# A change to a kernel

A Trainium2 kernel in raw Bass. Each change is traced through the code before it is run; then its result is given, and at the end why.

## The inputs

From the reference program:

~~~python
D_MODEL = 1024
BATCH = 1
SEQ = 512
DEPTH = 2
DEC_BATCH = 8
DEC_SEQ = 8
PAST_LEN = 512
PAGE_SIZE = 128
N_MIXERS = 2
N_NSA_LAYERS = (DEPTH + 1) // 2
N_GDN_LAYERS = DEPTH // 2
NSA_HEAD_DIM = 64
NSA_HEADS = D_MODEL // NSA_HEAD_DIM
NSA_KV_GROUPS = 4
NSA_Q_WIDTH = NSA_HEADS * NSA_HEAD_DIM
NSA_KV_WIDTH = NSA_KV_GROUPS * NSA_HEAD_DIM
NSA_N_KV = 6
NSA_CACHED = 4
NSA_IN = NSA_Q_WIDTH + NSA_N_KV * NSA_KV_WIDTH + 3 * NSA_HEADS
CMP_BLOCK = 32
CMP_STRIDE = 16
SEL_BLOCK = 64
SEL_TOP_N = 8
WINDOW = 512
NSA_Q_BLOCK = 64
FORCE_BONUS = 1e4
REL_BUCKETS = 32
REL_MAX_DIST = 128
GDN_HEAD_K = 128
GDN_HEAD_V = 128
GDN_QK_HEADS = D_MODEL // GDN_HEAD_K
GDN_V_HEADS = 2 * GDN_QK_HEADS
GDN_QK_W = GDN_QK_HEADS * GDN_HEAD_K
GDN_V_W = GDN_V_HEADS * GDN_HEAD_V
GDN_CONV = 4
GDN_CONV_CH = 2 * GDN_QK_W + GDN_V_W
GDN_IN = GDN_CONV_CH + GDN_V_W + 2 * GDN_V_HEADS
GDN_CHUNK = 64
FFN_HIDDEN = 4 * D_MODEL
RMS_EPS = 1e-6
NEG_INF = -1e30
~~~

The reference program's inputs, by name, type and shape:

~~~text
x_prompt: float32 [1, 512, 1024]
x_sample: float32 [8, 8, 1024]
cache_kv: float32 [1, 40, 128, 4, 4, 64]
cache_win: float32 [1, 8, 512, 2, 4, 64]
state_ssm: float32 [1, 8, 16, 128, 128]
state_conv: float32 [1, 8, 3, 4096]
page_table: int32 [8, 4]
rel_bias: float32 [32, 16]
norm_mix: float32 [2, 1024]
norm_ffn: float32 [2, 1024]
norm_final: float32 [1024]
nsa_w_in: float32 [1, 1024, 2608]
nsa_w_out: float32 [1, 1024, 1024]
nsa_cmp_w1: float32 [1, 2, 32, 64, 64]
nsa_cmp_w2: float32 [1, 2, 64, 64]
nsa_cmp_pe: float32 [1, 2, 32, 64]
gdn_w_in: float32 [1, 1024, 6176]
gdn_conv_w: float32 [1, 4, 4096]
gdn_a_log: float32 [1, 16]
gdn_dt_bias: float32 [1, 16]
gdn_norm_w: float32 [1, 128]
gdn_w_out: float32 [1, 2048, 1024]
ffn_w1: float32 [2, 1024, 4096]
ffn_w2: float32 [2, 4096, 1024]
~~~

## The kernel

This version passes the check below. Parts that the changes do not touch are left out, as marked.

~~~python
from contextlib import ExitStack
import numpy as np
import concourse.bass as bass
from concourse import mybir
F32 = mybir.dt.float32
I32 = mybir.dt.int32
ALU = mybir.AluOpType
ACT = mybir.ActivationFunctionType
AX = mybir.AxisListType.X
D = 1024
KD = D // 128
TP = 512
NSEQ, TD = 8, 8
TS = NSEQ * TD
T = TP + TS
PT = TP // 128
# ... lines 17 to 26 left out
GH, GV = 8, 16
# ... lines 28 to 75 left out
CONST = constants()
CCOL, _at = {}, 0
for _k, _v in CONST.items():
    CCOL[_k] = (_at, _at + _v.shape[1])
# ... lines 80 to 86 left out
def release_semaphores(S, keep=()):
# ... lines 88 to 90 left out
    S.nc.all_engine_barrier(sem_only=True)
    S.held = kept
def keep_busy(S, times, bank, at=0):
    n = (512 - at) // 32
    for _ in range(times):
        S.nc.tensor.matmul(S.ps[:, bank, at:at + 32 * n], S.ones[:], S.ones[:, 0:32].unsqueeze(1).broadcast_to([128, n, 32]),
                           start=True, stop=True, skip_group_check=True)
# ... lines 98 to 104 left out
        self.product = S.sem(f"{name}_product")
# ... lines 106 to 113 left out
        self.S, self.kslots = S, kslots
# ... lines 115 to 120 left out
def dense_prefetch(sp, S, nxt, prev=None):
# ... lines 122 to 151 left out
def dense_products(pe, S, d, moving, scaled=None, between=None):
# ... lines 153 to 183 left out
        for it in range(iters):
# ... lines 185 to 195 left out
def dense_chunks(eng, S, d, emit, after=None, ready=None):
# ... lines 197 to 221 left out
        self.index = index
# ... lines 223 to 226 left out
        self.scaled = S.sem(f"{name}_scaled")
def norm_scalar(act, S, n, arrived=None):
# ... lines 229 to 241 left out
def norm_vector(dve, S, n, between=None):
# ... lines 243 to 262 left out
        S.pages_in = S.sem("pages_in")
        self.squared, self.added, self.summed = S.sem("x_squared"), S.sem("x_added"), S.sem("x_summed")
        self.weighted = S.sem("x_weighted")
        self.mean, self.root, self.rstd = S.sem("x_mean"), S.sem("x_root"), S.sem("x_rstd")
# ... lines 267 to 342 left out
def nsa_in_stage(S):
    nc = S.nc
    NS = NSEQ + 1
    STR = PAST // CST
# ... lines 347 to 349 left out
    sem = S.sem
# ... lines 351 to 357 left out
    late = [sem(f"cmp_pages3_{q}") for q in ("sp", "pool")]
    prompt_in, product, bias_set = sem("cmp_prompt_in"), sem("cmp_product"), sem("cmp_bias_set")
# ... lines 360 to 362 left out
        sb = lambda name, shape: ctx.enter_context(nc.sbuf_tensor(name, shape, F32))
# ... lines 364 to 366 left out
        shifted, total = sb("cmp_shifted", [128, NS * STR + 8]), sb("cmp_total", [128, NS * STR + 8])
# ... lines 368 to 592 left out
def prompt_attention_stage(S):
    nc = S.nc
    NJ = PT * 4
    with ExitStack() as ctx:
        sb = lambda name, shape: ctx.enter_context(nc.sbuf_tensor(name, shape, F32))
# ... lines 598 to 611 left out
        sem = S.sem
        vt_mm, vt_out, consts, neg_set = sem("pa_vt_mm"), sem("pa_vt_out"), sem("pa_consts"), sem("pa_neg_set")
        score, biased, maxed, exped = sem("pa_score"), sem("pa_biased"), sem("pa_maxed"), sem("pa_exped")
        fac_step, fac_set, scaled = sem("pa_fac_step"), sem("pa_fac_set"), sem("pa_scaled")
# ... lines 616 to 619 left out
        S.keys_in, S.rows_in, S.blocks_in = ([sem(f"da_{k}_in{b}") for b in range(KV_BUFFERS)] for k in ("keys", "rows", "blocks"))
# ... lines 621 to 631 left out
        slot, at = {}, 0
# ... lines 633 to 640 left out
        chunk_no, at = {}, 0
# ... lines 642 to 814 left out
            v.tensor_scalar(cneg[:], S.c("cmp_mask"), -NEG, NEG, ALU.mult, ALU.add).then_inc(neg_set, 1)
# ... lines 816 to 924 left out
def decode_attention_stage(S):
    nc = S.nc
    WINDOWS = [(0, 1), (1, 1), (0, 0), (1, 0)] + [(n, br) for n in range(2, NSEQ) for br in (1, 0)]
    NW = len(WINDOWS)
    last = {n: max(w for w in range(NW) if WINDOWS[w][0] == n) for n in range(NSEQ)}
    with ExitStack() as ctx:
        sb = lambda name, shape: ctx.enter_context(nc.sbuf_tensor(name, shape, F32))
        sem = S.sem
# ... lines 933 to 939 left out
        cst = sb("dcst", [128, 3, NSEQ])
# ... lines 941 to 950 left out
        centered, cexp, normal, ct_mm, ct_out = (sem(f"da_{k}") for k in ("centered", "cexp", "normal", "ct_mm", "ct_out"))
# ... lines 952 to 1244 left out
        self.product = S.sem(f"{name}_product")
# ... lines 1246 to 1249 left out
        self.kind, self.part, self.index, self.units = kind, part, index, units
class Ended:
    def __init__(self, product, c11, c22, c21, c12, u3_set, blocks=4):
        self.product, self.blocks = product, blocks
        self.read = {1: c11, 5: c12, 6: u3_set, 4: c21}
        self.c22, self.c21, self.c12 = c22, c21, c12
# ... lines 1256 to 1286 left out
        sem = lambda name: S.sem(f"final_{name}")
        self.squared, self.added, self.weighted = sem("squared"), sem("added"), sem("weighted")
        self.summed, self.mean, self.root, self.rstd = sem("summed"), sem("mean"), sem("root"), sem("rstd")
        self.diagonal, self.spread, self.copied = sem("diagonal"), sem("spread"), sem("copied")
        self.halves = sem("halves")
        self.scaled, self.scaled_last, self.out = sem("scaled"), sem("scaled_last"), sem("y_out")
# ... lines 1293 to 1324 left out
def final_tensor(pe, S, f, c12):
    nc = S.nc
    pe.wait_ge(c12, 23)
    def total(c):
# ... lines 1329 to 1378 left out
def mlp_stage(S, layer, index, nxt, block, prev, xn_free):
    nc = S.nc
    d = S.dense[f"mlp{layer}"]
    sem = lambda name: S.sem(f"mlp{layer}_{name}")
# ... lines 1383 to 1389 left out
    with ExitStack() as ctx:
        sb = lambda name, shape: ctx.enter_context(nc.sbuf_tensor(f"{name}{layer}", shape, F32))
# ... lines 1392 to 1395 left out
        prod = sb("prod", [128, 2, 2, T])
# ... lines 1397 to 1400 left out
        squared, sq_added, mean_mm, mean, root, rstd = (sem(k) for k in ("squared", "sq_added", "mean_mm", "mean", "root", "rstd"))
        w_summed, p1_read, u2_set, u3_set = sem("w_summed"), sem("p1_read"), sem("u2_set"), sem("u3_set")
        c11_up, c11_down, c22, c21, c12 = sem("c11_up"), sem("c11_down"), sem("c22"), sem("c21"), sem("c12")
        normal, hidden, x_added = sem("normal"), sem("hidden"), sem("x_added")
# ... lines 1405 to 1656 left out
def add_seven_stage(S, name, pairs, q, nxt, room=None, back=None, block=None):
    nc = S.nc
    d = S.dense[name]
    sem = lambda k: S.sem(f"{name}_{k}")
# ... lines 1661 to 1663 left out
    with ExitStack() as ctx:
        sb = lambda k, shape: ctx.enter_context(nc.sbuf_tensor(f"{name}_{k}", shape, F32))
# ... lines 1666 to 1673 left out
        c11, c22, c21, c12, x_added, x_back = (sem(k) for k in ("c11", "c22", "c21", "c12", "x_added", "x_back"))
# ... lines 1675 to 1680 left out
        def moving(p, pair):
            at = q[:, pair // q.shape[2], pair % q.shape[2]]
# ... lines 1683 to 1741 left out
        def _(pool):
            g = nc.gpsimd
            def sum_weights(n):
# ... lines 1745 to 1749 left out
                at = 4 * per * n
# ... lines 1751 to 1774 left out
        def _(dve):
# ... lines 1776 to 1784 left out
            for n in range(4):
# ... lines 1786 to 1804 left out
                v.tensor_tensor(x21, x21, e, ALU.add).then_inc(c21, 1)
                after(3)
                x12 = S.x[:, m, HT:T]
                v.tensor_tensor(x12, x12, c, ALU.add).then_inc(c12, 1)
            dve.wait_ge(c12, 4)
        return Ended(d.product, c11, c22, c21, c12, u3_set), (d.product, 21 + order(3).index(6) + 1)
def gdn_in_stage(S):
# ... lines 1812 to 1814 left out
    sem = lambda name: S.sem(f"gi_{name}")
    NB = 16
    NT = PT + 1
    PRE = 3 + TP + NSEQ * (TD + 3)
    CV = PRE - 3
    GATE_MM, TURN, SUMS, PAIRS = 1, 2, 5, 6
    ORDER = ((0, 0), (0, 1), (0, 2), (0, 3), (1, 0), (1, 1), (1, 2), (1, 3), (2, 0), (2, 1), (3, 0), (3, 1),
             (2, 2), (2, 3), (3, 2), (3, 3))
    head_of = lambda n, m: 8 * ORDER[n][0] + 2 * ORDER[n][1] + m
    with ExitStack() as ctx:
        sb = lambda name, shape: ctx.enter_context(nc.sbuf_tensor(f"gi_{name}", shape, F32))
        hist, convw = sb("hist", [128, 32, 24]), sb("convw", [128, 128])
        last3 = sb("last3", [128, 32, 3])
        x_sum = [*(S.shared[:].rearrange("p (s a t) -> p s a t", s=3, a=4)[:, s] for s in range(3)), sb("x_sum", [128, 4, HT])[:]]
# ... lines 1829 to 1836 stand in the diff
        ab = sb("ab", [128, NT, 2 * GV])
        w0, w1 = sb("w0", [128, NT, GV]), sb("w1", [128, NT, GV])
        gseq = sb("gseq", [TS, NSEQ, GV])
        spare = S.x[:].rearrange("p k t -> p (k t)")
        pre = spare[:, 0:4 * PRE].rearrange("p (c t) -> p c t", c=4)
        cv = spare[:, 4 * PRE:6 * PRE].rearrange("p (c t) -> p c t", c=2)
        ab_row = spare[0:2 * GV, 6 * PRE:6 * PRE + T]
        xq = S.xn[:].rearrange("p (a m) (h t) -> p a (m h) t", m=2, h=2)
# ... lines 1845 to 1848 left out
        squared, sq_added, mean_mm, root, rstd = (sem(k) for k in ("squared", "sq_added", "mean_mm", "root", "rstd"))
        w_summed, p1_read, p5_read, p6_read = sem("w_summed"), sem("p1_read"), sem("p5_read"), sem("p6_read")
        u2_set, u3_set, c11, c22, c21, c12 = (sem(k) for k in ("u2_set", "u3_set", "c11", "c22", "c21", "c12"))
        normal, last_set, last_seen = sem("normal"), sem("last_set"), sem("last_out")
        tap0, conv1, conv, silu = sem("tap0"), sem("conv1"), sem("conv"), sem("silu")
# ... lines 1854 to 1860 stand in the diff
            slot, s2 = unit % SLOTS, unit % 2
# ... lines 1862 to 1864 left out
        def moving(p, pair):
            return {1: xq[:, pair, 0], 2: xq[:, pair, 2], 3: xq[:, pair, 3], 5: x_sum[0][:, pair],
# ... lines 1867 to 1876 stand in the diff
                dense_prefetch(sp, S, d)
            sp.dma_start(abw[:], S.dram["gdn_ab_w"]).then_inc(loaded, 16)
            sp.dma_start(params[:, 0, :], S.dram["gdn_a_log"].broadcast_to([128, GV])).then_inc(loaded, 16)
            sp.dma_start(params[:, 1, :], S.dram["gdn_dt_bias"].broadcast_to([128, GV])).then_inc(loaded, 16)
            sp.dma_start(hist[:], S.dram["conv_hist"]).then_inc(loaded, 16)
            sp.dma_start(convw[:], S.dram["conv_w"]).then_inc(loaded, 16)
            sp.dma_start(S.gnormw[:], S.dram["gdn_norm_w"]).then_inc(loaded, 16)
            sp.dma_start(S.x_dram[:], S.x[:].rearrange("p k t -> p (k t)")).then_inc(spilled, 16)
            def conv_out(hg, first, last, blocks_done):
                sp.wait_ge(last_set, 2 * blocks_done)
                rows, at = S.out["conv"][hg][:, first:last], slice(8 * hg + first, 8 * hg + last)
                sp.dma_start(rows[:, :, 0:3], last3[:, at, :]).then_inc(last_seen, 16)
                sp.dma_start(rows[:, :, 3:27], hist[:, at, :]).then_inc(last_seen, 16)
            for u in range(SLOTS, NB):
# ... lines 1891 to 1894 left out
                if u == 13:
                    conv_out(1, 0, 8, 8)
            for u in range(SLOTS):
                sp.wait_ge(d.product, 7 * (NB - SLOTS + u + 1))
                sp.dma_start(S.ring[:, u], z.weights[u]).then_inc(z.loaded[u], 16)
                if u == 0:
                    conv_out(2, 0, 4, 10)
                    conv_out(3, 0, 4, 12)
                if u == 2:
# ... lines 1904 to 1911 stand in the diff
            def after_block(n):
                b, e_ = (S.ps[:, 4 * ((n + 1) % 2) + k, :] for k in (1, 3))
                if n >= 1:
                    pe.wait_ge(u3_set, min(n, NB))
                    pe.wait_ge(c21, min(n, NB))
# ... lines 1917 to 1936 left out
                if n == SUMS:
                    pe.wait_ge(gate, 11)
                    for i in range(NT):
                        r = 128 if i < PT else TS
                        upto, after = (S.c("incl"), S.c("after")) if i < PT else (S.c("incl_seq"), S.c("after_seq"))
# ... lines 1942 to 1959 left out
            def unit_sums(e):
                pe.wait_ge(square, e + 1)
                for half, k in enumerate(sum_banks(e)):
                    mm = nc.tensor.matmul(S.ps[:, k, 0:HT], S.ones[:], root_of(e)[:, half * HT:half * HT + HT], start=True, stop=True)
                mm.then_inc(sum_mm, 1)
# ... lines 1965 to 1975 left out
            for n in range(NB):
                base = 4 * (n % 2)
                pe.wait_ge(d.loaded[n % SLOTS], 16 * (n // SLOTS + 1))
                for p in PRODUCTS:
                    if n >= 2:
                        if p == 1:
                            pe.wait_ge(c11, n - 1)
                        elif p == 5:
                            pe.wait_ge(c12, n - 1)
                        elif p == 6:
                            pe.wait_ge(u3_set, n - 1)
                        elif p == 4:
                            pe.wait_ge(c21, n - 1)
# ... lines 1989 to 2004 left out
                    for pair in range(4):
                        if n == 0 and p == 1:
                            pe.wait_ge(weighted, pair + 1)
                        mm = nc.tensor.matmul(S.ps[:, base + BANK[p], 0:HT], stationary(p, n, pair), moving(p, pair),
# ... lines 2009 to 2022 stand in the diff
            for k in range(1, KD, 2):
                a_.activation(S.xn[:, k], S.x[:, k], ACT.Copy, scale=S.normw[:, 2 * KD + k:2 * KD + k + 1]).then_inc(weighted_odd, 1)
# ... lines 2025 to 2030 stand in the diff
                    act.wait_ge(silu, 4 * (n - 1) + 2 * m + 2)
                h = head_of(n, m)
# ... lines 2033 to 2039 stand in the diff
                              cv[:, m, TP + 3:].rearrange("p (n t) -> p n t", t=TD + 3)[:, :, 0:TD], ACT.Silu).then_inc(silu, 1)
            def unit_square(e):
# ... lines 2042 to 2051 stand in the diff
                act.wait_ge(silu, 4 * n + 2 * m + 2)
                a_.activation(root_of(e), S.gq[:, c], ACT.Square).then_inc(square, 1)
            def unit_roots(e):
                act.wait_ge(sum_mm, e + 1)
                if e + 2 == TURN:
                    act.wait_ge(gate, 2)
                for half, k in enumerate(sum_banks(e)):
                    a_.activation(root_of(e)[:, half * HT:half * HT + HT], S.ps[:, k, 0:HT], ACT.Sqrt,
                                  bias=S.eps[:]).then_inc(unit_root, 1)
            for n in range(NB + 4):
                base = 4 * (n % 2)
                if n == 1:
                    act.wait_ge(mean_mm, 1)
# ... lines 2065 to 2071 stand in the diff
                    if n:
                        act.wait_ge(u3_set, n)
                    a_.activation(p1[:], S.ps[:, base, 0:HT], ACT.Copy).then_inc(p1_read, 1)
                if n == SUMS + 1:
                    act.wait_ge(cumsum_mm, 1)
                    for at, dst in ((0, S.upto), (80, S.rest)):
                        a_.activation(dst[:, 0:PT, :], S.ps[:, base + 1, HT + at:HT + at + 64].rearrange("p (i h) -> p i h", h=GV),
                                      ACT.Exp).then_inc(lut, 1)
                        a_.activation(dst[0:TS, PT, :], S.ps[0:TS, base + 1, HT + at + 64:HT + at + 80], ACT.Exp).then_inc(lut, 1)
                    a_.activation(S.pairw[:], S.gdec[:], ACT.Exp).then_inc(decay_set, 1)
                    a_.activation(S.total[:], S.ps[:, base + 3, HT:HT + 64].rearrange("p (i h) -> p i h", h=GV),
                                  ACT.Exp).then_inc(lut, 1)
                    a_.activation(S.total_seq[:], S.ps[:, base + 3, HT + 64:HT + 192].rearrange("p (n h) -> p n h", h=GV),
                                  ACT.Exp).then_inc(lut, 1)
                if n < NB:
                    act.wait_ge(d.product, 7 * n + STEP[5])
                    if n:
# ... lines 2089 to 2095 stand in the diff
                        act.wait_ge(u2_set, n)
# ... lines 2097 to 2101 left out
                if n == 4:
                    act.wait_ge(gate, 6)
# ... lines 2104 to 2126 stand in the diff
            g = nc.gpsimd
# ... lines 2128 to 2139 left out
            def normalise(n):
                at = 2 * (n % 2)
                p = pre[:, at:at + 2]
                seqs = lambda a: a.rearrange("p c (n t) -> p c n t", t=TD + 3)
                if n == 0:
                    pool.wait_ge(rstd, 1)
# ... lines 2146 to 2149 left out
                    g.memset(pre[:, :, 0:3], 0.0).then_inc(zeroed, 1)
                    pool.wait_ge(loaded, 96)
                if n >= 2:
                    pool.wait_ge(conv, 2 * n - 2)
# ... lines 2154 to 2170 stand in the diff
            sum_weights(0)
# ... lines 2172 to 2177 left out
            for n in range(1, NB + 1):
                normalise(n - 1)
# ... lines 2180 to 2188 stand in the diff
            for k in range(0, KD, 2):
                v.tensor_scalar(S.xn[:, k], S.x[:, k], S.normw[:, 2 * KD + k:2 * KD + k + 1], None, ALU.mult).then_inc(weighted, 1)
# ... lines 2191 to 2198 left out
            def convolve(n, m):
                c, h = 2 * n + m, head_of(n, m)
                p = pre[:, 2 * (n % 2) + m]
                dve.wait_ge(normal, 3 * n + 3)
                dve.wait_ge(tap0, c + 1)
                tap = lambda t: convw[:, 4 * h + t:4 * h + t + 1]
                c_ = cv[:, m, 0:CV]
                for t in range(1, 4):
                    if t > 1:
# ... lines 2208 to 2213 stand in the diff
                tile = roots[e % 2]
                v.reciprocal(tile, tile).then_inc(unit_rstd, 1)
                dve.wait_ge(unit_rstd, e + 1)
                v.scalar_tensor_tensor(out=S.gq[:, c], in0=S.gq[:, c], scalar=unit_scale(e),
                                       in1=tile, op0=ALU.mult, op1=ALU.mult).then_inc(unit, 1)
# ... lines 2219 to 2224 left out
            for n in range(NB + 4):
# ... lines 2226 to 2228 left out
                if n == 1:
                    dve.wait_ge(root, 2)
                    v.reciprocal(S.rstd[:, 1], root_tile).then_inc(rstd, 1)
                    dve.wait_ge(rstd, 1)
                if n == GATE_MM + 1:
                    dve.wait_ge(gate_mm, 1)
                    for half in range(2):
                        v.tensor_tensor(ab_row[:, half * HT:half * HT + HT], S.ps[0:2 * GV, base + 1 + 2 * half, 0:HT],
                                        S.rstd[0:2 * GV, 1, half * HT:half * HT + HT], ALU.mult).then_inc(gate_row, 1)
# ... lines 2238 to 2257 left out
                if n == PAIRS + 1:
                    dve.wait_ge(pair_mm, 1)
                    dve.wait_ge(unit_root, 2 * (PAIRS - 2) + 1)
                    by_head = lambda a: a.rearrange("p (i h) -> p i h", h=GV)
                    w, ws = S.pairw[:, 0:PT, :], S.pairw[0:TS, PT, :]
# ... lines 2263 to 2265 left out
                    v.tensor_tensor(w, w, by_head(S.ps[:, base + 1, HT + 80:HT + 144]), ALU.mult).then_inc(pair_set, 1)
# ... lines 2267 to 2273 stand in the diff
                    dve.wait_ge(p6_read, n + 1)
# ... lines 2275 to 2281 stand in the diff
                    if n:
                        dve.wait_ge(c21, n)
# ... lines 2284 to 2286 left out
                    if n:
                        dve.wait_ge(normal, 3 * n)
                    v.tensor_tensor(prod[:, 1, HT:T], u3[:], p5[:], ALU.add).then_inc(c22, 1)
                    after(4)
                    v.tensor_tensor(prod[:, 1, 0:HT], u3[:], e_, ALU.add).then_inc(c21, 1)
                    after(3)
                    dve.wait_ge(u2_set, n + 1)
# ... lines 2294 to 2308 stand in the diff
    return 128 ** -0.5 if e % 4 < 2 else 1.0
class Counted:
    def __init__(self, S, name, steps):
        self.order = {e: {step: i + 1 for i, step in enumerate(names)} for e, names in steps.items()}
        self.sem = {e: S.sem(f"{name}_{e}") for e in steps}
# ... lines 2314 to 2327 left out
def wait_step(eng, c, e, job, step=None):
    n = len(c.order[e])
    k = 0 if step is None else c.order[e][step]
    eng.wait_ge(c.sem[e], job * n + (n + k))
# ... lines 2332 to 2339 left out
def seq_total(S, hg, j):
    return S.total_seq[:, :, bass.ds(hg * 4 + j, 1)].broadcast_to([128, NSEQ, 128])
def gdn_stage(S):
    nc = S.nc
    zd, out_d = S.dense["gdn_z"], S.dense["gdn_out"]
# ... lines 2345 to 2351 stand in the diff
        tiles = sb("gdn_tiles", [128, 2, len(names), 4, 128])
        buf = [{k: tiles[:, p, n] for n, k in enumerate(names)} for p in range(2)]
        wide = [{k: b[k].rearrange("p j t -> p (j t)") for k in names} for b in buf]
        inverse = tiles[:, :, names.index("tt")]
        turned = lambda b, rows: wide[b]["t"][0:rows, 256:512].rearrange("p (j t) -> p j t", j=4)
        pair = lambda b, rows: compact(buf[b]["kdec"], rows)
# ... lines 2358 to 2364 left out
        NQ = Counted(S, "gdn_norm_seq", NORM_STEPS)
        xn_ready, z_out, gated = sem("gdn_xn_ready"), sem("gdn_z_out"), sem("gdn_gated")
        upper_zero = sem("gdn_upper_zero")
        late_inverse, late_unit = sem("gdn_late_inverse"), sem("gdn_late_unit")
        state_out, seq_in, seq_out = sem("gdn_state_out"), sem("gdn_seq_in"), sem("gdn_seq_out")
        S.seq_stored = (seq_out, 64)
        zm_zero, zm_k, zm_q, zm_used = sem("gdn_zm_zero"), sem("gdn_zm_k"), sem("gdn_zm_q"), sem("gdn_zm_used")
        seq_decayed, ue_set, ue_used, seq_mm, seq_add = (
            sem(f"gdn_{x}") for x in ("seq_decayed", "ue_set", "ue_used", "seq_mm", "seq_add"))
# ... lines 2374 to 2394 left out
        def _(sp):
            for hg in range(4):
# ... lines 2397 to 2400 left out
                sp.dma_start(S.out["state"][hg], state[:]).then_inc(state_out, 16)
# ... lines 2402 to 2407 left out
                    sp.dma_start(S.ring[:, u % SLOTS], nxt.weights[unit]).then_inc(nxt.loaded[u % SLOTS], 16)
# ... lines 2409 to 2414 stand in the diff
            g = nc.gpsimd
            def g_rows(c, b, i, job, hg, pr):
# ... lines 2417 to 2419 left out
                mask = S.c("incl_seq" if c is Q else "incl")[0:rows, 0:rows].unsqueeze(1).broadcast_to([rows, 4, rows])
                done(g.tensor_tensor(flat(buf[b]["t"], rows).rearrange("p (j t) -> p j t", j=4), mask,
                                     S.gdec[0:rows, i, 4 * hg:4 * hg + 4].unsqueeze(2).broadcast_to([rows, 4, rows]),
# ... lines 2423 to 2456 left out
            def last_gate():
                for m in N:
                    wait_step(pool, m, "act", 7, "out")
                for c in range(3):
                    pool.wait_ge(z_out, 13 + c)
                    o = S.gq[:, 28 + c, 0:TP]
                    g.tensor_tensor(o, o, zs[:, c, 0:TP], ALU.mult).then_inc(gated, 1)
                wait_step(pool, NQ, "act", 3, "out")
                o = S.gq[:, 28:31, TP:T]
                g.tensor_tensor(o, o, zs[:, 0:3, TP:T], ALU.mult).then_inc(gated, 1)
# ... lines 2467 to 2474 left out
            for hg in range(4):
                qkv = S.gq[:, 8 * hg:8 * hg + 8]
                for pr in range(3):
# ... lines 2478 to 2482 left out
                    for c, b, i, job in jobs(hg, pr):
# ... lines 2484 to 2491 stand in the diff
                    nh, np_ = (hg, pr + 1) if pr < 2 else (hg + 1, 0)
# ... lines 2493 to 2502 left out
        def _(pe):
            ident = S.c("ident")
            def tile_products(c, b, i, job, hg, pr, qkv):
# ... lines 2506 to 2515 left out
                if hg == 3 and pr == 0:
                    pe.wait_ge(late_unit, LATE)
# ... lines 2518 to 2659 left out
            def z_products(hg):
                for c in range(4):
                    n = 4 * hg + c
# ... lines 2663 to 2669 stand in the diff
                                wait_step(pe, C[1], "vec", hg * 2 + 2)
                            elif c == 1:
# ... lines 2672 to 2683 left out
            for hg in range(4):
# ... lines 2685 to 2689 left out
                for pr in range(2):
# ... lines 2691 to 2696 left out
                    first, second = [tile_back(c, b, i, job, norms_before(hg, pr)) for c, b, i, job in jobs(hg, pr)]
# ... lines 2698 to 2757 left out
        def _(act):
# ... lines 2759 to 2819 left out
            def silu_z(hg, c):
# ... lines 2821 to 2827 stand in the diff
            for hg in range(4):
# ... lines 2829 to 2866 left out
        def _(dve):
# ... lines 2868 to 2924 left out
                    yield
# ... lines 2926 to 2932 stand in the diff
                r = slice(TS, 128) if n is NQ else slice(0, 128)
# ... lines 2934 to 2942 left out
                wait_step(dve, n, "vec", nj, "rstd")
# ... lines 2944 to 2946 left out
            def tile_back(c, b, i, job, hg):
                bank = lambda k: S.ps[:, 4 * b + k, :].rearrange("p (j v) -> p j v", j=4)
                wait_step(dve, c, "pe", job, "value")
                done(v.tensor_tensor(buf[b]["u"][:], bank(0), S.beta[:, i, 4 * hg:4 * hg + 4].unsqueeze(2).broadcast_to([128, 4, 128]),
                                     ALU.mult), c, "vec")
                wait_step(dve, c, "pe", job, "state_read")
# ... lines 2953 to 2958 stand in the diff
                    else:
                        done(v.scalar_tensor_tensor(out=state[:, j, :], in0=state[:, j, :], scalar=S.total[:, i, 4 * hg + j:4 * hg + j + 1],
# ... lines 2961 to 2964 left out
            for hg in range(4):
                for pr in range(3):
# ... lines 2967 to 2975 left out
                    for k, _ in enumerate(merges[0]):
                        for f in merges[1:]:
                            next(f)
                        if k == 0:
                            for c, b, i, job in jobs(hg, pr):
                                query_key(c, b, job, hg, pr)
# ... lines 2982 to 2992 stand in the diff
                qd = wide[0]["qdec"]
                for j in range(4):
                    dve.wait_ge(zm_used, hg * 4 + j + 1)
                    v.tensor_copy(bass.AP(S.shared, ZM_AT + 512 * (j % 2) + 256, [[SHARED, 128], [128, 2], [32 + TD, 4], [1, TD]]),
                                  qd[:, TS * j:TS * j + TS].rearrange("p (a n t) -> p a n t", a=2, t=TD)).then_inc(zm_q, 1)
# ... lines 2998 to 3001 left out
                def by_sequence(j):
                    dve.wait_ge(ue_used, hg * 4 + j + 1)
                    v.tensor_tensor(ue[j % 2], B["u"][0:TS, j:j + 1, :].broadcast_to([TS, 4, 128]),
                                    S.c("seq_in_half")[0:TS, :].unsqueeze(2).broadcast_to([TS, 4, 128]), ALU.mult).then_inc(ue_set, 1)
# ... lines 3006 to 3008 left out
                last = norm_sum(NQ, 0, 3) if hg == 3 else iter(())
# ... lines 3010 to 3026 left out
def build(nc, dram, out):
    S = Tiles()
    S.nc, S.dram, S.out = nc, dram, out
    with ExitStack() as ctx:
        S.held = []
        S.sem = lambda name: new_semaphore(S, name)
        sb = lambda name, shape, dt=F32: ctx.enter_context(nc.sbuf_tensor(name, shape, dt))
        S.ps = ctx.enter_context(nc.psum_tensor("ps", [128, 8, 512], F32))
        S.pairs = S.ps[:].rearrange("p (a b) c -> p a b c", b=2)[:, :, :, 0:HT]
        S.x = sb("x", [128, KD, T])
        S.xn = sb("xn", [128, KD, T])
        S.ring = sb("ring", [128, SLOTS, 8 * 256])
        S.rstd = sb("rstd", [128, 2, T])
        S.ones = sb("ones", [128, 128])
        S.eps = sb("eps", [128, 1])
        S.cst = sb("cst", [128, dram["cst"].shape[1]])
        S.c = lambda name: S.cst[:, CCOL[name][0]:CCOL[name][1]]
        S.normw = sb("normw", [128, 5 * KD])
        S.near_dram = nc.dram_tensor("near_scratch", [H * 128, NEAR], F32)
        S.rows_dram = nc.dram_tensor("rows_scratch", [H * TD, ROW + 1], F32)
        S.gate_dram = nc.dram_tensor("gate_scratch", [TS, 3 * H], F32)
        S.x_dram = nc.dram_tensor("x_scratch", [128, KD * T], F32)
        S.dense = DenseStages(S, {"nsa_in": 1, "gdn_z": 1})
# ... lines 3050 to 3070 left out
        last = ctx.enter_context(ExitStack())
        with ExitStack() as gdn:
            sbg = lambda name, shape: gdn.enter_context(nc.sbuf_tensor(name, shape, F32))
# ... lines 3074 to 3084 stand in the diff
            ended, sums_read = gdn_out_stage(S, block)
# ... lines 3086 to 3097 left out
def inputs_on_device(v):
    a = {}
    a["x"] = feature(np.concatenate([v["x_prompt"].reshape(TP, D), v["x_sample"].reshape(TS, D)]))
    cst = dict(CONST)
# ... lines 3102 to 3144 left out
    first = [4 * hg + k for hg, k in ((0, 0), (0, 1), (0, 2), (0, 3), (1, 0), (1, 1), (1, 2), (1, 3), (2, 0), (2, 1), (3, 0),
# ... lines 3146 to 3192 left out
~~~

## The check

Each version is built for the chip and then run in the instruction-level simulator with its race detector on. The run must end, and the outputs must be finite and agree with the reference within bounds. A version can fail by a data race, a semaphore race, a deadlock, NaN or inf, wrong values, a read of memory that it has not written, or a refusal by the build. The simulator fills memory that was never written with NaN and refuses most reads of bytes that still belong to an earlier tile.

## Change 1, to the kernel above

~~~diff
--- before.py
+++ after.py
@@ -1829,8 +1829,7 @@
         wsum = sb("wsum", [128, 2, 3, 512])
         p1, p5, p6, u2, u3 = (sb(k, [128, HT]) for k in ("p1", "p5", "p6", "u2", "u3"))
         prod = sb("prod", [128, 2, T])
-        root2 = sb("root2", [128, T])
-        roots = (S.rstd[:, 0], root2[:])
+        roots = (S.rstd[:, 0], S.root2[:])
         root_tile = roots[0]
         abw = sb("abw", [128, KD, 2 * GV])
         params = sb("params", [128, 2, GV])
@@ -1854,7 +1853,7 @@
         square, sum_mm, unit_root, unit_rstd, unit = (sem(k) for k in ("square", "sum_mm", "unit_root", "unit_rstd", "unit"))
         gate_mm, gate_row, turned, gate, lut, cumsum_mm, zeroed = (
             sem(k) for k in ("gate_mm", "gate_row", "turned", "gate", "lut", "cumsum_mm", "zeroed"))
-        xn_scaled = sem("xn_scaled")
+        last_normal = sem("last_normal")
         decay_set, pair_mm, pair_odd, pair_set = sem("decay_set"), sem("pair_mm"), sem("pair_odd"), sem("pair_set")
         block = ctx.enter_context(nc.Block(no_gpsimd_drain=True))
         def stationary(p, unit, k):
@@ -1867,10 +1866,18 @@
                     6: x_sum[1][:, pair], 7: x_sum[2][:, pair], 4: x_sum[3][:, pair]}[p]
         SUMMED = {5: 1, 7: 2, 6: 3, 3: 4}
         X_SUMMED = {5: 1, 6: 2, 7: 3, 4: 4}
+        def scaled(eng, p, first, last, signal):
+            m = last - first
+            eng.tensor_tensor(p[:, first:last, 3:3 + TP], prod[:, first:last, 0:TP],
+                              S.rstd[:, 1:2, 0:TP].broadcast_to([128, m, TP]), ALU.mult).then_inc(signal, 1)
+            eng.tensor_tensor(p[:, first:last, 3 + TP:].rearrange("p c (n t) -> p c n t", t=TD + 3)[:, :, :, 3:],
+                              prod[:, first:last, TP:T].rearrange("p c (n t) -> p c n t", t=TD),
+                              S.rstd[:, 1, TP:T].rearrange("p (n t) -> p n t", t=TD).unsqueeze(1).broadcast_to([128, m, NSEQ, TD]),
+                              ALU.mult).then_inc(signal, 1)
         def root_of(e):
             return late_root(S, e) if e >= 16 - LATE else roots[e % 2]
         def sum_banks(e):
-            return (0, 2) if e == 15 else (1 + 4 * ((e + 3) % 2), 3 + 4 * ((e + 3) % 2))
+            return (0, 2) if e == 14 else (1 + 4 * ((e + 3) % 2), 3 + 4 * ((e + 3) % 2))
         @block.sync
         def _(sp):
             if not d.prefetched:
@@ -1904,8 +1911,10 @@
                     conv_out(2, 4, 8, 14)
             z.prefetched = True
             conv_out(3, 4, 6, 15)
-            conv_out(3, 6, 8, 16)
-            sp.wait_ge(last_seen, 224)
+            sp.wait_ge(last_set, 32)
+            sp.dma_start(S.out["conv"][3][:, 6:8], S.conv_tail).then_inc(last_seen, 16)
+            sp.wait_ge(last_seen, 192)
+            S.conv_stored = (last_seen, 208)
             sp.wait_ge(spilled, 16)
         @block.tensor
         def _(pe):
@@ -2009,14 +2018,14 @@
                                               start=pair == 0 and p in OPENS, stop=pair == 3, skip_group_check=True)
                     mm.then_inc(d.product, 1)
                 after_block(n)
+            pe.wait_ge(c11, NB - 1)
+            pe.wait_ge(c12, NB - 1)
+            unit_sums(14)
             pe.wait_ge(u3_set, NB)
             pe.wait_ge(c21, NB)
-            unit_sums(14)
-            pe.wait_ge(c11, NB - 1)
-            pe.wait_ge(c12, NB - 1)
             unit_sums(15)
             pe.wait_ge(c12, NB)
-            keep_busy(S, 8, 6)
+            keep_busy(S, 6, 6)
         @block.scalar
         def _(act):
             a_ = nc.scalar
@@ -2025,6 +2034,8 @@
             for k in range(KD):
                 a_.activation(sq[:, k], S.x[:, k], ACT.Square).then_inc(squared, 1)
             def first_tap(n, m):
+                if n == NB - 1 and m == 0:
+                    act.wait_ge(last_normal, 2)
                 act.wait_ge(normal, 3 * n + 3)
                 act.wait_ge(zeroed, 2)
                 if n:
@@ -2033,7 +2044,7 @@
                 a_.activation(cv[:, m, 0:CV], pre[:, 2 * (n % 2) + m, 0:CV], ACT.Copy,
                               scale=convw[:, 4 * h:4 * h + 1]).then_inc(tap0, 1)
             def silus(n, m):
-                act.wait_ge(conv, 2 * n + m + 1)
+                act.wait_ge(conv, 2 * n + (1 - m if n == NB - 1 else m) + 1)
                 c = head_of(n, m)
                 a_.activation(S.gq[:, c, 0:TP], cv[:, m, 0:TP], ACT.Silu).then_inc(silu, 1)
                 a_.activation(S.gq[:, c, TP:T].rearrange("p (n t) -> p n t", t=TD),
@@ -2042,10 +2053,10 @@
                 if e == 0:
                     act.wait_ge(rstd, 1)
                 if e == 15:
-                    act.wait_ge(unit, 16 - LATE)
-                elif e >= 16 - LATE:
                     act.wait_ge(d.product, 7 * NB)
-                elif e >= 2:
+                elif e >= 13:
+                    act.wait_ge(unit, e - 2)
+                elif 2 <= e < 16 - LATE:
                     act.wait_ge(unit, e - 1)
                 c = unit_chunk(e)
                 n, m = ORDER.index((c // 8, c % 8 // 2)), c % 2
@@ -2065,7 +2076,7 @@
                     for half in range(2):
                         a_.activation(root_tile[:, half * HT:half * HT + HT], S.ps[:, base + 1 + 2 * half, 0:HT], ACT.Sqrt,
                                       scale=1.0 / D, bias=S.eps[:]).then_inc(root, 1)
-                if 0 <= n - 3 < 16 - LATE:
+                if 0 <= n - 3 < 14:
                     unit_roots(n - 3)
                 if n < NB:
                     act.wait_ge(d.product, 7 * n + STEP[1])
@@ -2089,7 +2100,7 @@
                         act.wait_ge(c22, n)
                     a_.activation(p5[:], S.ps[:, base + 2, 0:HT], ACT.Copy).then_inc(p5_read, 1)
                 if 1 <= n <= NB:
-                    first_tap(n - 1, 0)
+                    first_tap(n - 1, 1 if n == NB else 0)
                 if n < NB:
                     act.wait_ge(d.product, 7 * n + STEP[6])
                     if n:
@@ -2104,23 +2115,22 @@
                     a_.activation(w1[:], w1[:], ACT.Ln).then_inc(lut, 1)
                     a_.activation(S.beta[:], ab[:, :, GV:], ACT.Sigmoid).then_inc(lut, 1)
                 if 1 <= n <= NB:
-                    first_tap(n - 1, 1)
+                    first_tap(n - 1, 0 if n == NB else 1)
                     if n == NB:
                         unit_square(15)
-                        for e in range(16 - LATE, 16):
-                            unit_roots(e)
-                    silus(n - 1, 0)
+                        unit_roots(14)
+                        unit_roots(15)
+                    silus(n - 1, 1 if n == NB else 0)
                 if n < NB:
                     act.wait_ge(d.product, 7 * n + STEP[2])
                     if n:
                         act.wait_ge(normal, 3 * n)
                     a_.activation(prod[:, 0, 0:HT], S.ps[:, base, 0:HT], ACT.Copy).then_inc(c11, 1)
                 if 1 <= n <= NB:
-                    silus(n - 1, 1)
-                if 2 <= n < 18 - LATE:
+                    silus(n - 1, 0 if n == NB else 1)
+                if 2 <= n < NB:
                     unit_square(n - 2)
                 if n == NB - 1:
-                    unit_square(13)
                     unit_square(14)
         @block.gpsimd
         def _(pool):
@@ -2154,17 +2164,24 @@
                 h = head_of(n, 0)
                 g.tensor_copy(seqs(p[:, :, 3 + TP:])[:, :, :, 0:3],
                               hist[:, h:h + 2, :].rearrange("p c (n t) -> p c n t", t=3)).then_inc(normal, 1)
-                pool.wait_ge(c11, n + 1)
-                pool.wait_ge(c12, n + 1)
-                g.tensor_tensor(p[:, :, 3:3 + TP], prod[:, :, 0:TP], S.rstd[:, 1:2, 0:TP].broadcast_to([128, 2, TP]),
-                                ALU.mult).then_inc(normal, 1)
-                g.tensor_tensor(seqs(p[:, :, 3 + TP:])[:, :, :, 3:], prod[:, :, TP:T].rearrange("p c (n t) -> p c n t", t=TD),
-                                S.rstd[:, 1, TP:T].rearrange("p (n t) -> p n t", t=TD).unsqueeze(1).broadcast_to([128, 2, NSEQ, TD]),
-                                ALU.mult).then_inc(normal, 1)
+                if n == NB - 1:
+                    pool.wait_ge(c22, NB)
+                    pool.wait_ge(c21, NB)
+                    scaled(g, p, 1, 2, normal)
+                else:
+                    pool.wait_ge(c11, n + 1)
+                    pool.wait_ge(c12, n + 1)
+                    scaled(g, p, 0, 2, normal)
             def keep_last(n):
                 h = head_of(n, 0)
                 p = pre[:, 2 * (n % 2):2 * (n % 2) + 2]
                 pool.wait_ge(normal, 3 * n + 3)
+                if n == NB - 1:
+                    pool.wait_ge(last_normal, 2)
+                    g.tensor_copy(S.conv_tail[:, :, 0:3], p[:, :, TP:TP + 3]).then_inc(last_set, 1)
+                    g.tensor_copy(S.conv_tail[:, :, 3:].rearrange("p c (n t) -> p c n t", t=3),
+                                  p[:, :, 3 + TP:].rearrange("p c (n t) -> p c n t", t=TD + 3)[:, :, :, TD:]).then_inc(last_set, 1)
+                    return
                 g.tensor_copy(last3[:, h:h + 2, :], p[:, :, TP:TP + 3]).then_inc(last_set, 1)
                 g.tensor_copy(hist[:, h:h + 2, :].rearrange("p c (n t) -> p c n t", t=3),
                               p[:, :, 3 + TP:].rearrange("p c (n t) -> p c n t", t=TD + 3)[:, :, :, TD:]).then_inc(last_set, 1)
@@ -2180,9 +2197,6 @@
                 if n + 1 < NB:
                     sum_weights(n + 1)
                 keep_last(n - 1)
-            pool.wait_ge(d.product, 7 * NB)
-            for k in range(4):
-                g.tensor_tensor(S.xn[:, k], S.xn[:, k], S.rstd[:, 1], ALU.mult).then_inc(xn_scaled, 1)
         @block.vector
         def _(dve):
             v = nc.vector
@@ -2208,6 +2222,24 @@
                         dve.wait_ge(conv1, 2 * c + t - 1)
                     i = v.scalar_tensor_tensor(out=c_, in0=p[:, t:t + CV], scalar=tap(t), in1=c_, op0=ALU.mult, op1=ALU.add)
                     i.then_inc(conv1 if t < 3 else conv, 1)
+            def convolve_last():
+                n = NB - 1
+                dve.wait_ge(c11, NB)
+                dve.wait_ge(c12, NB)
+                dve.wait_ge(conv, 2 * n - 2)
+                scaled(v, pre[:, 2 * (n % 2):2 * (n % 2) + 2], 0, 1, last_normal)
+                dve.wait_ge(normal, 3 * n + 3)
+                dve.wait_ge(last_normal, 2)
+                for t in range(1, 4):
+                    for i, m in enumerate((1, 0)):
+                        h = head_of(n, m)
+                        if t == 1:
+                            dve.wait_ge(tap0, 2 * n + i + 1)
+                        else:
+                            dve.wait_ge(conv1, 4 * n + 2 * t - 3 + i)
+                        v.scalar_tensor_tensor(out=cv[:, m, 0:CV], in0=pre[:, 2 * (n % 2) + m, t:t + CV],
+                                               scalar=convw[:, 4 * h + t:4 * h + t + 1], in1=cv[:, m, 0:CV],
+                                               op0=ALU.mult, op1=ALU.add).then_inc(conv1 if t < 3 else conv, 1)
             def unit_length(e):
                 c = unit_chunk(e)
                 dve.wait_ge(unit_root, 2 * e + 2)
@@ -2267,7 +2299,9 @@
                     v.tensor_tensor(ws, ws, S.ps[0:TS, base + 1, HT + 144:HT + 160], ALU.mult).then_inc(pair_set, 1)
                 if 0 <= n - 4 < 16 - LATE:
                     unit_length(n - 4)
-                if 1 <= n <= NB:
+                if n == NB:
+                    convolve_last()
+                elif 1 <= n < NB:
                     convolve(n - 1, 0)
                 if n < NB:
                     dve.wait_ge(p1_read, n + 1)
@@ -2275,7 +2309,7 @@
                     if n:
                         dve.wait_ge(c12, n)
                     v.tensor_tensor(u2[:], p1[:], p6[:], ALU.add).then_inc(u2_set, 1)
-                if 1 <= n <= NB:
+                if 1 <= n < NB:
                     convolve(n - 1, 1)
                 if n < NB:
                     after(7)
@@ -2294,15 +2328,15 @@
                     v.tensor_tensor(prod[:, 0, HT:T], u2[:], c, ALU.add).then_inc(c12, 1)
             dve.wait_ge(unit, 16 - LATE)
 NORM_TURN = 4
-LATE = 3
-LATE_AT = ((0, 0), (0, 1), (1, 0))
+LATE = 4
+LATE_AT = {(0, 0): 12, (0, 1): 15, (1, 0): 13, (1, 1): 14}
 LEVELS = (2, 4, 8, 16, 32)
 SEQ_LEVELS = (2, 4)
 ZM_AT = 4 * T
 SMALL_AT = ZM_AT + NSEQ * 128
 SHARED = 3 * 4 * HT
 def late_root(S, e):
-    return S.rstd[:, 0] if e == 15 else S.shared[:, T * (e - 16 + LATE):T * (e - 15 + LATE)]
+    return {12: S.state[:], 13: S.rstd[:, 0], 14: S.root2[:], 15: S.shared[:, 0:T]}[e]
 def unit_chunk(e):
     return 8 * (e // 4) + e % 4
 def unit_scale(e):
@@ -2345,7 +2379,7 @@
     with ExitStack() as ctx:
         sb = lambda name, shape: ctx.enter_context(nc.sbuf_tensor(name, shape, F32))
         sem = S.sem
-        state = sb("gdn_state", [128, 4, 128])
+        state = S.state[:, 0:512].rearrange("p (j v) -> p j v", j=4)
         zs = S.shared[:, 0:ZM_AT].rearrange("p (c t) -> p c t", c=4)
         small = S.shared[:, SMALL_AT:SMALL_AT + 24].rearrange("p (b k j) -> p b k j", b=2, k=3)
         names = ("a", "t", "tt", "u", "qk", "qdec", "kb", "vb", "kdec")
@@ -2409,6 +2443,7 @@
                 sp.wait_ge(seq_add, hg * 8 + 8)
                 sp.dma_start(S.out["seq_state"][hg], seq_state).then_inc(seq_out, 16)
             out_d.prefetched = True
+            sp.wait_ge(*S.conv_stored)
             sp.wait_ge(state_out, 64)
         @block.gpsimd
         def _(pool):
@@ -2484,8 +2519,8 @@
                         query_key(c, b, job)
                     for c, b, i, job in jobs(hg, pr):
                         query_decay(c, b, i, job, qkv)
-                    if hg == 0 and pr < 2:
-                        for k in range(4 + 2 * pr, 6 + 2 * pr):
+                    if hg == 0 and pr == 0:
+                        for k in range(KD):
                             g.tensor_tensor(S.xn[:, k], S.xn[:, k], S.rstd[:, 1], ALU.mult).then_inc(xn_ready, 1)
                     if hg and pr == 0:
                         gate(hg - 1)
@@ -2663,7 +2698,7 @@
                     unit, pair = n // 2, 3 - c % 2
                     for k in range(KD):
                         if k == 0:
-                            pe.wait_ge(xn_ready, KD - 4)
+                            pe.wait_ge(xn_ready, KD)
                             pe.wait_ge(zd.loaded[unit % SLOTS], 16 * (unit // SLOTS + 1))
                             if c == 0:
                                 wait_step(pe, C[1], "act", hg * 2 + 2)
@@ -2821,7 +2856,7 @@
                 n = 4 * hg + c
                 act.wait_ge(zd.product, n + 1)
                 if n == 0:
-                    act.wait_ge(late_unit, LATE - 1)
+                    act.wait_ge(late_unit, 2)
                 if hg:
                     act.wait_ge(gated, n - 3)
                 a_.activation(halves(zs[:, c]), S.pairs[:, 3 - c % 2], ACT.Silu).then_inc(z_out, 1)
@@ -2926,7 +2961,7 @@
             def unit_length(e):
                 c, tile = unit_chunk(e), late_root(S, e)
                 v.reciprocal(tile, tile).then_inc(late_inverse, 1)
-                dve.wait_ge(late_inverse, e - 15 + LATE)
+                dve.wait_ge(late_inverse, [*LATE_AT.values()].index(e) + 1)
                 v.scalar_tensor_tensor(out=S.gq[:, c], in0=S.gq[:, c], scalar=unit_scale(e), in1=tile, op0=ALU.mult,
                                        op1=ALU.mult).then_inc(late_unit, 1)
             def norm_sum(n, b, nj):
@@ -2953,6 +2988,8 @@
                 wait_step(dve, c, "pe", job, "state")
                 if i == 0 and hg:
                     dve.wait_ge(state_out, 16 * hg)
+                elif i == 0:
+                    dve.wait_ge(late_unit, 1)
                 for j in range(4):
                     if i == 0:
                         done(v.tensor_copy(state[:, j, :], bank(2)[:, j, :]), c, "vec")
@@ -2982,11 +3019,11 @@
                             for _ in range(2):
                                 for f in tail:
                                     next(f)
+                    if (hg, pr) in LATE_AT:
+                        unit_length(LATE_AT[hg, pr])
                     if pr < 2:
                         for c, b, i, job in jobs(hg, pr):
                             tile_back(c, b, i, job, hg)
-                    if (hg, pr) in LATE_AT:
-                        unit_length(16 - LATE + LATE_AT.index((hg, pr)))
                 B = buf[0]
                 dve.wait_ge(zm_zero, 1)
                 wait_step(dve, Q, "pool", hg, "qdec")
@@ -3074,11 +3111,16 @@
             S.gq = sbg("gdn_qkv", [128, 32, T])
             with ExitStack() as gates:
                 sbt = lambda name, shape: gates.enter_context(nc.sbuf_tensor(name, shape, F32))
-                S.gdec, S.beta, S.upto, S.rest, S.pairw = (sbt(f"gdn_{k}_tok", [128, PT + 1, GV])
-                                                           for k in ("g", "beta", "upto", "rest", "pair"))
-                S.total, S.total_seq = sbt("gdn_total", [128, PT, GV]), sbt("gdn_total_seq", [128, NSEQ, GV])
+                S.gdec, S.beta, S.upto, S.pairw = (sbt(f"gdn_{k}_tok", [128, PT + 1, GV])
+                                                   for k in ("g", "beta", "upto", "pair"))
+                S.total = sbt("gdn_total", [128, PT, GV])
+                at = CCOL["cmp_mask"][0]
+                S.total_seq = S.cst[:, at:at + NSEQ * GV].rearrange("p (n h) -> p n h", h=GV)
+                S.rest = S.cst[:, at + 128:at + 128 + (PT + 1) * GV].rearrange("p (i h) -> p i h", h=GV)
+                S.conv_tail = S.cst[:, at + 208:at + 262].rearrange("p (c t) -> p c t", c=2)
                 S.gnormw = sbt("gdn_gnormw", [128, 1])
                 S.shared = sbt("gdn_shared", [128, SHARED])
+                S.root2, S.state = sbt("gdn_root", [128, T]), sbt("gdn_state", [128, T])
                 gdn_in_stage(S)
                 gdn_stage(S)
             block = last.enter_context(nc.Block(no_gpsimd_drain=True))
~~~

### Trace

1. The hunks in order.
 - `root2` moves from a stage tile to `S.root2`.
 - Semaphore `xn_scaled` goes and `last_normal` comes.
 - A helper `scaled` is added. `sum_banks` gives (0, 2) to e=14 instead of e=15.
 - SP: `conv_out(3, 6, 8, 16)` becomes one DMA from `S.conv_tail`. The wait on `last_seen` goes from 224 to 192, and 208 is kept in `S.conv_stored`.
 - - PE: the waits before `unit_sums(14)` and `unit_sums(15)` in the tail change, and `keep_busy` runs 6 times.
 - ACT: block 15 runs half m=1 first. `unit_square` waits and the `unit_roots` range change.
 - Pool: block 15 scales only m=1, `keep_last(15)` writes `conv_tail`, and the `xn` scaling leaves.
 - DVE: `convolve_last` is added.
 - `LATE` becomes 4, with new tiles for the late roots.
 - gdn stage: `state` is a view of `S.state`. There are waits on `conv_stored` and `late_unit`, all 8 `xn` scalings come at (0,0), and `unit_length` comes before `tile_back`.
 - Build: `rest`, `total_seq` and `conv_tail` become views of `S.cst` at `cmp_mask`.

2. Late root tiles. e=12 uses the fresh `S.state`. e=13 uses `S.rstd[:, 0]`, last used by e=10, and `act.wait_ge(unit, e - 2)` is 11, so units 0..10 are done. e=14 uses `root2`, last used by e=11, with wait 12. DVE runs `unit_length(11)` at n=15 and needs `unit_root` 24, set by ACT at n=14. ACT reaches `unit_square(14)` at the end of n=15, so there is no cycle. e=15 writes `shared[:, 0:T]` after product 112, when PE has finished reading `x_sum`. These close.

3. Sum banks. `after_block(15)` appears to place e=13 in banks 1 and 3 (call left out). e=14 goes to 0 and 2 after `c11` 15 and `c12` 15, the last readers of block 14. e=15 goes to 1 and 3, which ACT reads in `unit_roots(13)` at n=16. Can PE overwrite too early? `unit_sums(15)` waits `square` 16, and that increment is attached to `unit_square(15)`, behind `unit_roots(13)` on ACT. The Trainium skill's PSUM page states that the ScalarE queue is strict FIFO and that increments on engine instructions fire at completion. This closes with the small reservation that FIFO is stated for the queue.

4. Block 15 convolution. DVE waits `c11` 16, `c12` 16 and `conv` 28, then writes `pre[:, 2]`. Pool's `keep_last(13)` read that slot. DVE had waited `normal` 45 before `prod[:, 1]` of block 15, and normalise(14) follows `keep_last(13)` on Pool. Pool scales m=1 after `c22` 16 and `c21` 16, which cover `prod[:, 1]`. `normal` still ends at 48 and `last_normal` at 2.

5. Counts. `tap0` 31 is m=1 and 32 is m=0, and `convolve_last` waits 31, 32. `conv1` starts at 60; t=1 gives 61, 62; t=2 waits 61, 62 and gives 63, 64; t=3 waits 63, 64. `conv` 31 is m=1, and `silus(15, 1)` waits 30+0+1=31; `silus(15, 0)` waits 32. All agree. ACT's `first_tap(15, 0)` waits `last_normal` 2, which needs only earlier work. No deadlock.

6. The gdn stage. `late_unit` order is 12, 15, 13, 14. The copy into `state` at i=0 waits `late_unit` 1, so e=12 is finished. `silu_z` at n=0 overwrites `zs[:, 0]`, the tile of e=15, after `late_unit` 2. PE at hg 3 waits 4. `late_inverse` uses the index in the same order. `xn_ready` reaches 8 at (0,0), and PE waits 8. These close.

7. `S.cst` views. 128+80+54 = 262 columns from `cmp_mask`. The widths and the order of the constants are left out, so whether a constant still needed is hit cannot be settled. `conv_tail` is [128, 2, 27], matching the 3+24 columns stored per head. ORDER[15] is (3, 3), so heads 6:8 of group 3 are right.

8. The count of `last_seen`. Each `conv_out` issues two DMAs, each adding 16. The old total of 224 is 14 DMAs, so seven calls. Now six calls remain, 12 DMAs, 192. The tail DMA is the thirteenth, total 208. The order on SP is:
 `sp.dma_start(S.out["conv"][3][:, 6:8], S.conv_tail).then_inc(last_seen, 16)`
 `sp.wait_ge(last_seen, 192)`
 Does 192 mean the first twelve are done? The thirteenth is already issued on the same semaphore. Any twelve of the thirteen can satisfy it, or partial counts of several.

9. Does queue order save it? The Trainium skill's DMA page says completion is not FIFO per issuing engine, and that two in-flight DMAs sharing a semaphore let a later one fill the count of an earlier one. `conv_out(3, 4, 6, 15)` issues its two DMAs shortly before, and no printed wait separates them from the thirteenth except `last_set` 32, which Pool sets and which says nothing of these DMAs. So the wait at 192 can be met by different increments.

10. What rests on it. `last3` and `hist` are tiles of `gdn_in_stage`, free after its `ExitStack`. `gdn_tiles` of the next stage may take their place. The full wait, `sp.wait_ge(*S.conv_stored)`, comes only at the end of SP's program there. An early pass at 192 would leave a DMA reading memory being rewritten. `conv_tail` itself outlives the stage, so only the other twelve are at stake. Other printed DMA waits differ: `loaded` 96 is its full total of six DMAs, and `state_out` 16·hg has no later DMA in flight, as the next store needs the state that DVE rewrites after the wait.

11. Weighing. The engine-side rework closes on counts and reuse. The one fault is the wait at 192 after the thirteenth increment is in flight. It is in the program on every schedule, though the early pass itself is only possible. A detector of ambiguous waits should report it before any overwrite of `hist` or `last3`. The forecast is a semaphore race. Doubt remains on whether DMAs of one queue are taken as ordered by the check, and on the unseen width of `cmp_mask`.

Verdict before the run: it fails with a semaphore race (chance of passing: 27 in 100).

### Result

The version failed with a semaphore race.

~~~text
SemaphoreRace: SP (I-8953) waits for semaphore $129 gi_last_out >= 192, which can be met by SP (I-8933) (incremented it to 80), SP (I-8934) (incremented it to 96), SP (I-8936) (incremented it to 112), SP (I-8937) (incremented it to 128), SP (I-8943) (incremented it to 144), SP (I-8944) (incremented it to 160), SP (I-8948) (incremented it to 176), SP (I-8949) (incremented it to 192) and also by SP (I-8934) (incremented it to 96), SP (I-8936) (incremented it to 112), SP (I-8937) (incremented it to 128), SP (I-8943) (incremented it to 144), SP (I-8944) (incremented it to 160), SP (I-8948) (incremented it to 176), SP (I-8949) (incremented it to 192), SP (I-8951) (incremented it to 208): on hardware the wait may pass after either.
~~~

## Trying a fix

Step 8 found this fault: SP (I-8953) is the wait for 192 on gi_last_out, I-8949 the twelfth store's increment, and I-8951 the thirteenth's, from S.conv_tail, reaching 208. Moving the wait before that store lets it count only the twelve stores whose source tiles end with the stage.

~~~diff
--- before.py
+++ after.py
@@ -1912,7 +1912,7 @@
             z.prefetched = True
             conv_out(3, 4, 6, 15)
+            sp.wait_ge(last_seen, 192)
             sp.wait_ge(last_set, 32)
             sp.dma_start(S.out["conv"][3][:, 6:8], S.conv_tail).then_inc(last_seen, 16)
-            sp.wait_ge(last_seen, 192)
             S.conv_stored = (last_seen, 208)
             sp.wait_ge(spilled, 16)
~~~

All twelve earlier stores are issued before the wait, 12 times 16 is 192, and the thirteenth increment is now ordered after it. The later wait for 208 is the full total. No engine feeds the twelve stores after SP blocks, except through last_set, so no cycle appears. The remaining risks are a second fault that the race hid, above all in the views of S.cst whose width is left out, and a release of last_seen in a left-out line. Chance of passing: 80 in 100.

The patched version passed the check.

The patched version passes: the wait for 192 on `last_seen` was the only fault the check reported, though no chip ran it. The patch cures it and keeps the `S.conv_tail` store in flight past the stage, until the wait for 208. It gives up the overlap of that store with the twelve earlier ones, which it does not depend on. One `conv_out` call is left out, but the message bears out the number twelve: the last increment before the tail store's reaches 192, and each adds 16. The try's "except through last_set" is not exact: each `conv_out` waits on `last_set` before it issues its stores, so when SP blocks at 192 those waits have passed and no other engine has to feed the twelve stores.

## Why change 1 failed

An increment that a wait does not count is safe when it is ordered after the wait, or after the increments that the wait counted. The tail store had neither order. The Trainium skill's DMA page gives the reason: completion is not FIFO per issuing engine, and DMAs in flight on one semaphore can fill each other's count.

Before the change the wait was for 224, the full total, so no increment was left over.

A chip could therefore leave the stage while a store still reads `last3` or `hist`, which are stage tiles. Their reuse by `gdn_tiles` is likely, but the allocation is not printed and the damage was not run.

The trace in hindsight. The trace's forecast was right. Steps 8 and 9 decided it: the tail DMA is issued before the wait for 192 on the same semaphore.

Step 8's "Any twelve of the thirteen can satisfy it" and step 10's "only the other twelve are at stake" are too wide against the message. It leaves only the last nine increments unsettled, eight of them before the tail, and takes the first 64 as met.

The total of seven calls, now six, rests on the old constant 224, since one `conv_out` call is left out. Step 3's call of `unit_sums(13)` in `after_block(15)` (its banks 1 and 3 follow from the printed `sum_banks`) and step 7's constants also rest on lines left out. The patched version keeps the engine rework and the `S.cst` views, so the check accepts them.

To carry over. When a full-total DMA wait is lowered so that a later DMA may stay in flight, check whether that DMA increments the same semaphore; if it does, its increment must be ordered after the wait or after the increments that the wait counts. Where it is ordered after neither, issue the DMA after the wait or give it its own semaphore.
